# A change to a kernel

A Trainium2 kernel in raw Bass. Each change is traced through the code before it is run; then its result is given, and at the end why.

## The inputs

From the reference program:

~~~python
D_MODEL = 1024
BATCH = 1
SEQ = 1024
DEPTH = 2
DEC_BATCH = 1
DEC_SEQ = 32
PAST_LEN = 2048
CHUNK = 64
EPS = 1e-6
DH = 64
H_A = D_MODEL // (2 * DH)
A_W = H_A * DH
H_I = 8
D_I = 64
K_TOP = 256
QBLK = 64
N_BUCKETS = 32
T5_MAX_DIST = 1024
DK_B = 128
DV_B = 128
H_B = D_MODEL // (2 * DV_B)
B_KW = H_B * DK_B
B_VW = H_B * DV_B
H_C = D_MODEL // DH
C_W = H_C * DH
C_BACK = 8
C_WIN = C_BACK * CHUNK
REL_CLIP = 128
D_FF = ((-(-8 * D_MODEL // 3) + 255) // 256) * 256
N_EVEN = (DEPTH + 1) // 2
N_ODD = DEPTH // 2
EVEN_SIZES = (A_W, A_W, A_W, H_I * D_I, D_I, H_I, B_KW, B_KW, B_VW, B_VW)
EVEN_IN = sum(EVEN_SIZES)
kernel_name = "hybrid_streaming_dsa_hgrn2_chunkband"
F32 = jnp.float32
_drawn_inputs = setup_inputs
def setup_inputs(seed: int = 0) -> dict:
    key = jax.random.key(seed)
    ks = jax.random.split(key, 26)
    def nrm(k, shape, s):
        return jax.random.normal(k, shape, F32) * s
    c_buf = min(C_WIN, PAST_LEN)
    return {
        "x_prompt": nrm(ks[0], (BATCH, SEQ, D_MODEL), 1.0),
        "x_sample": nrm(ks[1], (DEC_BATCH, DEC_SEQ, D_MODEL), 1.0),
        "c_prompt": nrm(ks[2], (BATCH, D_MODEL), 1.0),
        "c_sample": nrm(ks[3], (DEC_BATCH, D_MODEL), 1.0),
        "cache_a_k": nrm(ks[4], (N_EVEN, DEC_BATCH, PAST_LEN, H_A, DH), 1.0),
        "cache_a_v": nrm(ks[5], (N_EVEN, DEC_BATCH, PAST_LEN, H_A, DH), 1.0),
        "cache_a_kidx": nrm(ks[6], (N_EVEN, DEC_BATCH, PAST_LEN, D_I), 1.0),
        "state_b": nrm(ks[7], (N_EVEN, DEC_BATCH, H_B, DK_B, DV_B), 0.5),
        "cache_c_k": nrm(ks[8], (N_ODD, DEC_BATCH, c_buf, H_C, DH), 1.0),
        "cache_c_v": nrm(ks[9], (N_ODD, DEC_BATCH, c_buf, H_C, DH), 1.0),
        "w_ada": nrm(ks[10], (DEPTH, D_MODEL, 6 * D_MODEL), 0.3 * D_MODEL ** -0.5),
        "b_ada": nrm(ks[11], (DEPTH, 6 * D_MODEL), 0.02),
        "norm_mix": 1.0 + nrm(ks[12], (DEPTH, D_MODEL), 0.05),
        "norm_ffn": 1.0 + nrm(ks[13], (DEPTH, D_MODEL), 0.05),
        "norm_final": 1.0 + nrm(ks[14], (D_MODEL,), 0.05),
        "w_in_even": nrm(ks[15], (N_EVEN, D_MODEL, EVEN_IN), D_MODEL ** -0.5),
        "w_out_even": nrm(ks[16], (N_EVEN, A_W + B_VW, D_MODEL), (A_W + B_VW) ** -0.5),
        "t5_table": nrm(ks[17], (N_BUCKETS, H_A), 0.5),
        "lb_logits": nrm(ks[18], (N_EVEN + 1, B_KW), 0.5),
        "norm_b_out": 1.0 + nrm(ks[19], (N_EVEN, B_VW), 0.05),
        "w_in_odd": nrm(ks[20], (N_ODD, D_MODEL, 3 * C_W), D_MODEL ** -0.5),
        "w_out_odd": nrm(ks[21], (N_ODD, C_W, D_MODEL), C_W ** -0.5),
        "rel_table_c": nrm(ks[22], (N_ODD, 2 * REL_CLIP + 1, H_C), 0.5),
        "w_ffn_gate": nrm(ks[23], (DEPTH, D_MODEL, D_FF), D_MODEL ** -0.5),
        "w_ffn_up": nrm(ks[24], (DEPTH, D_MODEL, D_FF), D_MODEL ** -0.5),
        "w_ffn_down": nrm(ks[25], (DEPTH, D_FF, D_MODEL), D_FF ** -0.5),
    }
def setup_inputs(seed=0):
    import zlib
    import numpy as np
    out = dict(_drawn_inputs(seed))
    spreads = {}
    factors = {'cache_a_k': 5.438,
     'cache_a_v': 4.295,
     'cache_a_kidx': 4.522,
     'cache_c_k': 5.286,
     'cache_c_v': 4.239,
     'norm_ffn': 4.753,
     't5_table': 8.0,
     'norm_b_out': 8.0,
     'rel_table_c': 7.034}
    for name, (base, spread) in spreads.items():
        noise = np.random.default_rng([zlib.crc32(name.encode()), seed]).standard_normal(out[name].shape)
        drawn = base * np.exp(spread * noise) if base else spread * noise
        out[name] = __import__('jax').numpy.asarray(drawn.astype(out[name].dtype))
    for name, factor in factors.items():
        out[name] = (out[name] * factor).astype(out[name].dtype)
    return out
~~~

## The kernel

This version passes the check below. Parts that the changes do not touch are left out, as marked.

~~~python
import math
from contextlib import ExitStack
import numpy as np
import concourse.bass as bass
from concourse import mybir
F32 = mybir.dt.float32
I32 = mybir.dt.int32
I16 = mybir.dt.int16
BF16 = mybir.dt.bfloat16
F32R = mybir.dt.float32r
ACT = mybir.ActivationFunctionType
ALU = mybir.AluOpType
AX_X = mybir.AxisListType.X
P = 128
# ... lines 15 to 17 left out
S = 32
# ... lines 19 to 21 left out
DH = 64
HA = 8
HC = 16
HB = 4
# ... lines 26 to 30 left out
TILES = T // P
THIRD = N // 3
# ... lines 33 to 45 left out
class Tools:
    def __init__(self, nc):
        self.nc, self.stack, self.sems = nc, ExitStack(), []
    def sb(self, name, shape, dt=F32):
        return self.stack.enter_context(self.nc.sbuf_tensor(name, shape, dt))
    def ps(self, name, shape, dt=F32):
        return self.stack.enter_context(self.nc.psum_tensor(name, shape, dt))
    def sem(self, name):
        self.sems.append(self.nc.alloc_semaphore(name))
        return self.sems[-1]
# ... lines 56 to 76 left out
        last = passes(pe, out, *sides, start=k == 0, stop=k == len(blocks) - 1)
# ... lines 78 to 89 left out
TOK_WIDE = 256
TOK_TILES = [(lo, min(lo + P, N)) for lo in range(0, N, P)]
BLOCK, HALF, KH = N // 4, N // 2, KD // 2
# ... lines 93 to 106 left out
RING, RING_WIDE = 6, 8
# ... lines 108 to 163 left out
        self.step = {at: s for s, at in enumerate(steps)}
# ... lines 165 to 167 left out
        self.bank, self.free_after, self.read_no, self.copy_no = {}, {}, {}, {}
# ... lines 169 to 206 left out
        self.place, self.before, held, narrow, wide = [], [], {}, 0, 0
# ... lines 208 to 228 left out
class TrunkPlaces:
    def __init__(self, base, top):
        sums, kept, raw, ring = 2 * 4 * KH * P, 6 * 4 * HALF, 2 * 8 * KD * P, RING * 8 * KH * P
        after = base + 14 * QUAD
# ... lines 233 to 268 left out
def trunk_phase(nc, io, l, x, c, places, early, mix_stored, next_pair=None, samples_stored=None):
    last = l == 1
# ... lines 271 to 276 left out
    with Tools(nc) as m:
# ... lines 278 to 280 left out
        SUM_AT, KEPT_AT = places.sums - base, places.kept - base
# ... lines 282 to 316 left out
        rstd = [at(f"rstd{b}", [P, THIRD], F32, KEPT_AT + 4 * THIRD * (5 + b)) for b in range(2)]
# ... lines 318 to 363 left out
        def slot(u, i):
# ... lines 365 to 434 left out
        def place_free(eng, p, early=False):
# ... lines 436 to 530 left out
        def _(sp):
            def weights(u):
# ... lines 533 to 536 left out
                for a in range(2):
# ... lines 538 to 541 left out
                    elif kind == "tok":
                        half = slice(a * KD // 2, (a + 1) * KD // 2)
                        to, of = divmod(TOK_WIDE * j, 512)
# ... lines 545 to 697 left out
        def _(pe):
# ... lines 699 to 763 left out
            def up_products(f):
                u, b, n = UP_FIRST + f, f % 2, f // 2
                o, before = (f - 1) % 2, (f - 1) // 2
# ... lines 767 to 792 left out
            def bank_free(u, t):
                before = plan.free_after[u, t]
# ... lines 795 to 807 left out
            def seventh(u, product):
# ... lines 809 to 816 left out
                for b in range(2):
                    for k in range(2):
                        of = slice(P * (2 * side + k), P * (2 * side + k) + P)
# ... lines 820 to 1194 left out
        def _(dve):
# ... lines 1196 to 1345 left out
            def seventh_residual(u, product):
                j, bank = units[u][1], pair[plan.bank[u, product]]
# ... lines 1348 to 1420 left out
            def scale(k, t):
# ... lines 1422 to 1528 left out
def choosing(m, score, mask_sample_dram, room):
    rows = [(P, score_offset(i), P * (i + 1)) for i in range(2, TILES)] + [(S, SAMPLE_AT, SAMPLE_KEYS)]
    R = len(rows)
    least, flip, trial, keep = (m.sb(f"choose_{x}", [P, R], I32) for x in ("least", "flip", "trial", "keep"))
# ... lines 1533 to 1542 left out
        for j, (p, at, width) in enumerate(rows):
# ... lines 1544 to 1576 left out
        for j, (p, at, width) in enumerate(rows):
# ... lines 1578 to 1642 left out
def front_phase(nc, io, moving, low_at, score, c, next_pair):
    plan = FrontPlan()
    units, steps = plan.units, plan.steps
    with Tools(nc) as m:
# ... lines 1647 to 1668 left out
        turned, w_scaled = m.sem("f_turned"), m.sem("f_w_scaled")
# ... lines 1670 to 1692 left out
        rstd = ki_low
# ... lines 1694 to 1708 left out
        def _(sp):
            def weights(u):
# ... lines 1711 to 1714 left out
                if kind == "tok":
                    at, of = divmod(TOK_WIDE * what, 512)
# ... lines 1717 to 1936 left out
        def _(act):
            def relus(n):
# ... lines 1939 to 1942 left out
                act.activation(relu[n % 2][0:rows, :, 0:wide], dots[n % 2][0:rows, :, 0:wide], ACT.Relu,
                               scale=DH ** -0.5).then_inc(relu_ready, 1)
# ... lines 1945 to 2055 left out
        def _(dve):
# ... lines 2057 to 2105 left out
            dve.wait_ge(turned, 1)
# ... lines 2107 to 2112 left out
            for n, (i, rows, pair, src, lo, wide, at) in enumerate(plan.index):
                dve.wait_ge(relu_ready, n + 1)
                out = score[0:rows, at:at + wide]
                for hd in range(2):
                    by = w_index[0:rows, i, 2 * pair + hd:2 * pair + hd + 1]
                    if pair == hd == 0:
                        dve.tensor_scalar(out, relu[n % 2][0:rows, hd, 0:wide], by, None, ALU.mult).then_inc(scored, 1)
                    else:
                        dve.wait_ge(scored, 2 * n + hd if hd else 2 * first[at] + 2)
                        dve.scalar_tensor_tensor(out=out, in0=relu[n % 2][0:rows, hd, 0:wide], scalar=by, in1=out,
                                                 op0=ALU.mult, op1=ALU.add).then_inc(scored, 1)
# ... lines 2124 to 2137 left out
        self.after = after
        self.quads = [(lo, min(lo + 4, self.blocks)) for lo in range(0, self.blocks, 4)]
class FirstPair:
    def __init__(self, m, name, z, q0, k0, skew, width, at):
        nc = m.nc
        self.at, self.end = at, at + 8 * width + 8 * T
# ... lines 2144 to 2147 left out
        self.landed = m.sem(f"{name}_first")
# ... lines 2149 to 2155 left out
def attention_phase(nc, name, io, z, q0, k0, vt, v0, skew, width, heads, back, mask, side, ident, mix, first, s_stored, last_stored,
# ... lines 2157 to 2211 left out
    with Tools(nc) as m:
# ... lines 2213 to 2215 left out
        def sb(tile, shape):
            for n, (at, end) in enumerate(sorted(places)):
                if nc.sbuf_base <= at < nc.sbuf_base + 4 * math.prod(shape[1:]):
                    m.sb(f"{name}_kept_free{n}", [P, (end - nc.sbuf_base) // 4])
            return m.sb(tile, shape)
# ... lines 2221 to 2235 left out
        turn = [m.ps(f"{name}_turn{b}", [P, 512]) for b in range(2)]
# ... lines 2237 to 2256 left out
        prob_ready, turned, act_copied, dve_copied = (m.sem(f"{name}_{x}") for x in ("prob", "turned", "act_copied", "dve_copied"))
        inv_ready, out_done, finished, weighed = (m.sem(f"{name}_{x}") for x in ("inv", "out", "finished", "weighed"))
# ... lines 2259 to 2264 left out
        def values_done(eng, s):
            if tile(s) is not None:
                eng.wait_ge(out_done, tile(s) + 1)
            elif group(s) is not None:
                eng.wait_ge(turned, value_no[group(s)] + 1)
# ... lines 2270 to 2278 left out
        def _(sp):
# ... lines 2280 to 2294 left out
            def side_loads(g):
# ... lines 2296 to 2299 left out
                if g >= own_sides:
                    sp.wait_ge(turned, value_no[g - own_sides] + 1)
# ... lines 2302 to 2325 left out
            for g in range(pairs):
# ... lines 2327 to 2333 left out
                if g < pairs - 1:
                    sp.wait_ge(finished, 2 * (g + 1))
# ... lines 2336 to 2339 left out
            for half in range(2):
                sp.wait_ge(finished, 2 * pairs - 1 + half)
# ... lines 2342 to 2353 left out
        def _(pool):
# ... lines 2355 to 2357 left out
            def side_mask(piece):
                g, part = divmod(piece, 4)
# ... lines 2360 to 2371 left out
            def weigh(u):
                n, s = keys[units[u][1]], step_of["tile", u]
                pool.wait_ge(inv_ready, u + 1)
                for hd in range(2):
                    own = prob_of(s, hd)[:, 0:n]
                    pool.tensor_scalar(own, own, inv[:, 2 * u + hd:2 * u + hd + 1], 1.0, ALU.mult, ALU.mult).then_inc(weighed, 1)
# ... lines 2378 to 2408 left out
        def _(pe):
# ... lines 2410 to 2424 left out
            def turns(s, j):
# ... lines 2426 to 2438 left out
                last.then_inc(turned, 1)
            def values(s):
# ... lines 2441 to 2446 left out
                if u >= 8 and u % 4 == 0:
                    pe.wait_ge(finished, u // 4 - 1)
                at, bank = P * (u % 4), out[u // 4 % 2]
# ... lines 2450 to 2455 left out
            def spread_inverse(quad):
# ... lines 2457 to 2464 left out
                last.then_inc(turned, 1)
            def side_scores(s):
# ... lines 2467 to 2479 left out
                if side.tail:
# ... lines 2481 to 2485 left out
                    last.then_inc(turned, 1)
            def side_turns(s, j):
# ... lines 2488 to 2495 left out
                last.then_inc(turned, 1)
            def side_values(s):
# ... lines 2498 to 2511 left out
                last.then_inc(turned, 1)
            def side_turn_out(g):
                n = side_out_no[g]
                wait_copies(pe, max(n - 1, value_no[g] + 1))
                pe.transpose(turn[n % 2][0:DH, 0:P], s_o[g % 2][:], ident[:]).then_inc(turned, 1)
# ... lines 2517 to 2534 left out
        def _(dve):
            def logit(s, hd):
# ... lines 2537 to 2546 left out
                if s >= 3:
                    dve.wait_ge(turned, last_turn[s - 3] + 1)
# ... lines 2549 to 2551 left out
            def copy(s, j):
# ... lines 2553 to 2557 left out
                dve.wait_ge(turned, n + 1)
                values_done(dve, s - 2)
                dve.tensor_copy(probT[s % 2][:, cols], turn[n % 2][:, 0:cols.stop - cols.start]).then_inc(dve_copied, 1)
# ... lines 2561 to 2563 left out
            def finish(quad):
                g, part = divmod(quad, 2)
# ... lines 2566 to 2569 left out
                if mask is None:
                    dve.tensor_copy(oT[b][:, 512 * part:512 * part + 512], out[quad % 2][:]).then_inc(finished, 1)
                    return
                dve.wait_ge(act_copied, act_no[spread_no[quad] + 1])
                dve.tensor_tensor(oT[b][:, 512 * part:512 * part + 512], out[quad % 2][:], spread[quad % 2][:], ALU.mult
                                  ).then_inc(finished, 1)
            def side_logit(s, p):
                g = group(s)
                lo, hi = side.pieces[p]
                if p == 0:
                    if mask is not None:
                        dve.wait_ge(s_masked, 4 * G)
                        if g:
                            dve.wait_ge(turned, last_turn[step_of["side", g - 1]] + 1)
                    else:
                        dve.wait_ge(s_bias_in[g], 64)
                        if s >= 3:
                            dve.wait_ge(turned, last_turn[s - 3] + 1)
# ... lines 2588 to 2590 left out
            def side_tail(g):
                n = tail_no[g]
                dve.wait_ge(turned, n + 1)
# ... lines 2594 to 2602 left out
            def side_copy(s, j):
                n = turn_no[s, j]
                lo, hi = quads[j]
                dve.wait_ge(turned, n + 1)
# ... lines 2607 to 2609 left out
                else:
                    if group(s):
                        dve.wait_ge(turned, value_no[group(s) - 1] + 1)
                    done = dve.tensor_copy(s_tail[:], turn[n % 2][0:S, 0:P])
                done.then_inc(dve_copied, 1)
            def side_scale(g):
# ... lines 2616 to 2619 left out
                dve.wait_ge(turned, n + 1)
                if g >= 2:
                    dve.wait_ge(turned, side_out_no[g - 2] + 1)
                dve.tensor_scalar(s_o[g % 2][:], turn[n % 2][:, 0:DH], s_inv[:, g:g + 1], None, ALU.mult).then_inc(dve_copied, 1)
# ... lines 2624 to 2665 left out
        def _(act):
# ... lines 2667 to 2673 left out
            def copy(s, j):
# ... lines 2675 to 2679 left out
                act.wait_ge(turned, n + 1)
                values_done(act, s - 2)
                act.activation(probT[s % 2][:, cols], turn[n % 2][:, 0:cols.stop - cols.start], ACT.Copy).then_inc(act_copied, 1)
            def copy_spread(quad):
                n = spread_no[quad]
                act.wait_ge(turned, n + 1)
                if quad >= 2:
                    act.wait_ge(finished, quad - 1)
                act.activation(spread[quad % 2][:], turn[n % 2][:], ACT.Copy).then_inc(act_copied, 1)
# ... lines 2689 to 2692 left out
            def side_copy(s, j):
                n = turn_no[s, j]
                lo, hi = quads[j]
                act.wait_ge(turned, n + 1)
# ... lines 2697 to 2699 left out
                else:
                    if group(s):
                        act.wait_ge(turned, value_no[group(s) - 1] + 1)
                    done = act.activation(s_tail[:], turn[n % 2][0:S, 0:P], ACT.Copy)
                done.then_inc(act_copied, 1)
            def side_out(g):
                n = side_out_no[g]
                act.wait_ge(turned, n + 1)
                if g >= 2:
                    act.wait_ge(s_stored[g % 2], 32 * (g // 2))
                act.activation(s_oT[g % 2][:], turn[n % 2][0:DH, 0:P], ACT.Copy).then_inc(act_copied, 1)
# ... lines 2711 to 2738 left out
LEVELS = 7
SMALL = 5
ROUNDS = 3
ROUND = 3 * P
class RecurrenceHead:
    def __init__(self, m, io, c, score_at):
        nc = self.nc = m.nc
        at, self.io, self.c = nc.sbuf_base, io, c
# ... lines 2747 to 2757 left out
        self.lb_in, self.f_in, self.q_in, self.small_in, self.lb_steps, self.f_sig, self.q_sigmoid, self.f_done, self.gain_step = (
            m.sem(f"hg_{x}") for x in ("lb_in", "f0_in", "q0_in", "small_in", "lb", "f0_sig", "q0_sigmoid", "f0", "gain"))
    def loads(self, sp):
        sp.dma_start(self.lb[:], self.io["lb"]).then_inc(self.lb_in, 16)
        sp.dma_start(self.f[:], self.io["z0"][FB:FB + HB, :, 0:ROUND].rearrange("c p n -> p c n")).then_inc(self.f_in, 16)
        sp.dma_start(self.gnorm[:], self.io["norm_b"]).then_inc(self.small_in, 16)
        for b in range(4):
            own = slice(32 * b, 32 * b + 32)
            sp.dma_start(self.masks[own, 0, :], self.io["hg_masks"][own, LEVELS, own]).then_inc(self.small_in, 16)
            sp.dma_start(self.masks[own, 1:, :], self.io["hg_masks"][own, 0:SMALL, own]).then_inc(self.small_in, 16)
    def query_load(self, sp):
        sp.dma_start(self.q[:], self.io["z0"][QB:QB + HB, :, 0:ROUND].rearrange("c p n -> p c n")).then_inc(self.q_in, 16)
# ... lines 2770 to 2780 left out
    def bounds(self, dve):
# ... lines 2782 to 2787 left out
        dve.tensor_tensor(lbt[:, 1, :], lbt[:, 1, :], lbt[:, 0, :], ALU.mult).then_inc(self.lb_steps, 1)
        dve.wait_ge(self.lb_steps, 6)
        dve.tensor_scalar(lbt[:, 2, :], lbt[:, 1, :], -1.0, 1.0, ALU.mult, ALU.add).then_inc(self.lb_steps, 1)
# ... lines 2791 to 2796 left out
    def decays(self, dve):
        dve.wait_ge(self.f_sig, 1)
        dve.wait_ge(self.lb_steps, 7)
        for hd in range(HB):
            dve.tensor_scalar(self.f[:, hd], self.f[:, hd], self.lbt[:, 2, hd:hd + 1], self.lbt[:, 1, hd:hd + 1],
                              ALU.mult, ALU.add).then_inc(self.f_done, 1)
    def queries(self, dve):
        dve.wait_ge(self.q_sigmoid, 1)
        dve.tensor_tensor(self.q[:], self.q[:], self.q_sig[:], ALU.mult).then_inc(self.f_done, 1)
    def gains(self, dve):
# ... lines 2807 to 2810 left out
        for n in (1, 2, 3):
            dve.tensor_tensor(c.gains[:, n], c.gains[:, n], c.norms[:, n].unsqueeze(2).to_broadcast([P, KD, 2]), ALU.mult)
class RecurrenceInputs:
    def __init__(self, m):
        m.sb("hg_q0_place", [P, HB, ROUND])
        self.f, self.q = ([m.sb(f"hg_{x}{n}", [P, HB, ROUND]) for n in range(1, ROUNDS)] for x in "fq")
        self.v = m.sb("hg_v", [P, TILES + 1, HB * P])
        self.gate = m.sb("hg_gate", [P, HB, N])
        self.state = [m.sb(f"hg_state{b}", [P, HB, P]) for b in range(2)]
        self.state_in, self.v_first_in, self.v_in, self.gate_in = (m.sem(f"hg_{x}_in") for x in ("state", "v_first", "v", "gate"))
        self.f_in, self.q_in = ([m.sem(f"hg_{x}_in{n}") for n in range(1, ROUNDS)] for x in "fq")
    def loads(self, sp, io):
        for side, first, own, landed in ((self.f, FB, self.f_in, None), (self.q, QB, self.q_in, self.f_in[1])):
            for n in range(1, ROUNDS):
                lo, hi = ROUND * n, min(ROUND * n + ROUND, N)
# ... lines 2826 to 2834 left out
        sp.dma_start(self.gate[:], io["z0"][GB:GB + HB].rearrange("c p n -> p c n")).then_inc(self.gate_in, 16)
        sp.wait_ge(self.gate_in, 16)
        sp.dma_start(self.v[:, 3:TILES, :], v_of[:, 3:TILES, :]).then_inc(self.v_in, 16)
        sp.dma_start(self.v[0:S, TILES, :], io["zt0"][T:N, 512:1024]).then_inc(self.v_in, 16)
# ... lines 2839 to 2851 stand in the diff
        kT = [m.sb(f"hg_kT{b}", [P, HB * P]) for b in range(2)]
        junk = [m.sb(f"hg_junk{b}", [P, HB, P]) for b in range(2)]
        o = [m.sb(f"hg_o{b}", [P, HB, P]) for b in range(2)]
        rstd = m.sb("hg_rstd", [P, TILES + 1, HB])
        eps = m.sb("hg_eps", [P, 1])
        root_first = m.sb("hg_root_first", [P, 1])
        ring = [[m.ps(f"hg_ring{b}{pr}", [P, 512]) for pr in range(2)] for b in range(2)]
        kT_ps, dS, out, turn = (m.ps(f"hg_{x}_ps", [P, 512]) for x in ("kT", "dS", "out", "turn"))
        f_sig, f_done, q_done, gate_silu, gate_done = (
            m.sem(f"hg_{x}") for x in ("sig", "f", "q", "gate_silu", "gate"))
        f_pad, q_pad, v_pad, state_zero, near_zero, att_zero, eps_set = (
# ... lines 2863 to 2868 stand in the diff
        squared, root, inverse, o_scaled, o_turned, finished = (
            m.sem(f"hg_{x}") for x in ("squared", "root", "inverse", "o", "o_turned", "finished"))
        stored = m.sem("hg_stored")
# ... lines 2872 to 2878 stand in the diff
            if lv == 0:
                return f[n][:, heads, :]
            return prod[n % 2][lv - 1][:, heads, :]
        def block_totals(n, lv, pr, side):
# ... lines 2883 to 2889 stand in the diff
            return 2 * ((SMALL + 1) * n + slot) + pr + 1
        def tiles_at(n, at, offset):
            j, left = divmod(at - offset, 4)
            return [3 * n + j] if 0 <= n < ROUNDS - 1 and left == 0 and 0 <= j < 3 else []
        tile_at = list(range(TILES - 1)) + [TILES, TILES - 1]
        SWAPPED = TILES - 1
        def bank(name, p):
            main, spare = {"kT": (kT_ps, ring[0][0]), "out": (out, ring[0][1]), "dS": (dS, ring[1][0]), "turn": (turn, ring[1][1])}[name]
# ... lines 2898 to 2903 stand in the diff
                    eng.wait_ge(placed_mid, 4 * ROUNDS)
# ... lines 2905 to 2910 stand in the diff
                return
            before = p - 1 if p < SWAPPED else p - 2
            if before < 0:
                return
            if name == "kT":
                eng.wait_ge(kT_copied, before + 1)
# ... lines 2917 to 2923 stand in the diff
        def _(sp):
            own.loads(sp, io)
            for n in range(ROUNDS - 1):
                lo = ROUND * n
                sp.wait_ge(finished, 3 * n + 3)
                if n == 1:
                    sp.wait_ge(stored, 16)
                    ahead.mix_load(sp)
                sp.dma_start(mix[HB:2 * HB, :, lo:lo + ROUND].rearrange("c p n -> p c n"), gate[:, :, lo:lo + ROUND]
# ... lines 2933 to 2939 left out
            sp.dma_start(io["state_s"].rearrange("h k v -> k h v"), state[1][:]).then_inc(stored, 16)
            sp.wait_ge(state_ready, (TILES + 1) * HB)
            sp.dma_start(io["state_p"].rearrange("h k v -> k h v"), state[0][:]).then_inc(stored, 16)
            sp.wait_ge(finished, TILES + 1)
            lo = ROUND * (ROUNDS - 1)
            sp.dma_start(mix[HB:2 * HB, :, lo:N].rearrange("c p n -> p c n"), gate[:, :, lo:N]).then_inc(tail_stored, 16)
            sp.wait_ge(stored, 16 * (ROUNDS + 1))
            ahead.mix_done(sp)
        @block.gpsimd
        def _(pool):
            def complement(n, pr):
                if n:
# ... lines 2952 to 2965 stand in the diff
            for i in range(AHEAD):
                ahead.split(pool, i)
            ahead.done(pool)
        @block.vector
        def _(dve):
# ... lines 2971 to 2976 stand in the diff
                dve.wait_ge(pairs_done, slot_no(n, slot, pr))
                if n >= 2:
                    dve.wait_ge(placed_near, 4 * (n - 1))
                dve.wait_ge(near_zero, 2)
                bank = ring[slot % 2][pr]
                mask = masks[:, slot, :].bitcast(I32).unsqueeze(1).to_broadcast([P, 6, 32])
                dve.copy_predicated(near[n % 2][:, 6 * pr:6 * pr + 6, :], mask,
# ... lines 2984 to 2994 stand in the diff
                n, j = divmod(t, 3)
                dve.wait_ge(dS_done, p + 1)
                dve.wait_ge(out_done, p + 1)
                if t == 0:
                    dve.wait_ge(state_zero, 1)
                for hd in range(HB):
                    dve.scalar_tensor_tensor(out=state[s][:, hd, :], in0=state[s][:, hd, :],
                                             scalar=prod[n % 2][LEVELS - 1][:, hd, j:j + 1],
                                             in1=bank("dS", p)[:, P * hd:P * hd + P],
                                             op0=ALU.mult, op1=ALU.add).then_inc(state_ready, 1)
                if p < TILES:
                    dve.wait_ge(state_ready, HB * (p + 1))
            def inverse_roots(p):
                dve.wait_ge(root, p + 1)
                dve.reciprocal(rstd[:, p, :], rstd[:, p, :]).then_inc(inverse, 1)
            def finish(p):
# ... lines 3011 to 3014 left out
                dve.tensor_tensor(gate[:, :, lo:hi], bank("turn", p)[:].rearrange("p (h n) -> p h n", h=HB)[:, :, 0:hi - lo],
                                  gate[:, :, lo:hi], ALU.mult).then_inc(finished, 1)
            def place_late():
                n = ROUNDS - 1
                dve.wait_ge(out_done, 3 * (n - 1))
                dve.wait_ge(att_zero, 2)
                dve.wait_ge(masked, masked_no(n, SMALL, 1))
                for tiles in (slice(0, 1), slice(1, 3)):
                    for b in range(4):
# ... lines 3024 to 3030 stand in the diff
                if n == ROUNDS - 1:
                    dve.wait_ge(f_pad, 1)
# ... lines 3033 to 3044 stand in the diff
                    for t in tiles_at(n - 1, at, 3):
                        state_update(t)
                    for t in tiles_at(n - 1, at, 5):
                        inverse_roots(t)
# ... lines 3049 to 3061 left out
        def _(act):
            def fill(tile, value):
                shape = tile.shape
                source = c.ones[0:shape[0], 0:shape[2]].unsqueeze(1).to_broadcast(list(shape))
                return act.activation(tile, source, ACT.Copy, scale=value)
# ... lines 3067 to 3070 left out
            def clear():
                fill(state[0][:], 0.0).then_inc(state_zero, 1)
                fill(f[ROUNDS - 1][:, :, N - ROUND * (ROUNDS - 1):], 1.0).then_inc(f_pad, 1)
                fill(q[ROUNDS - 1][:, :, N - ROUND * (ROUNDS - 1):], 0.0).then_inc(q_pad, 1)
                for rows in (slice(32, 64), slice(64, P)):
                    fill(v[rows, TILES, :].rearrange("p (a n) -> p a n", a=HB), 0.0).then_inc(v_pad, 1)
            def silus(n):
                width = min(ROUND, N - ROUND * n)
                act.wait_ge(own.q_in[n - 1], 16)
                act.activation(q[n][:, :, 0:width], q[n][:, :, 0:width], ACT.Silu).then_inc(q_done, 1)
            for n in range(1, ROUNDS):
                width = min(ROUND, N - ROUND * n)
# ... lines 3083 to 3085 left out
                for hd in range(HB):
                    act.activation(f[n][:, hd, 0:width], f[n][:, hd, 0:width], ACT.Identity, bias=bounds[:, 1, hd:hd + 1],
                                   scale=bounds[:, 2, hd:hd + 1]).then_inc(f_done, 1)
                if n == 1:
                    clear()
            for n in range(1, ROUNDS):
                silus(n)
            def gate_silus():
                act.wait_ge(own.gate_in, 16)
                act.activation(gate[:], gate[:], ACT.Silu).then_inc(gate_silu, 1)
                act.wait_ge(eps_set, 1)
                act.activation(root_first[:], eps[:], ACT.Sqrt)
            def gate_scale(hd):
                act.wait_ge(gate_silu, 1)
                act.activation(gate[:, hd, :], gate[:, hd, :], ACT.Copy, scale=head.gnorm[:, hd:hd + 1]).then_inc(gate_done, 1)
            act.wait_ge(att_zero, 2)
            def place(n):
                if n >= 2:
                    act.wait_ge(out_done, 3 * (n - 1))
                for pr in range(2):
                    heads = slice(6 * pr, 6 * pr + 6)
                    act.wait_ge(pairs_done, slot_no(n, SMALL + 1, pr))
                    for b in (0, 2):
                        own_rows = slice(32 * b, 32 * b + 32)
                        act.activation(att[n % 2][own_rows, heads, 32 * b + 32:32 * b + 64],
                                       ring[(SMALL + 1) % 2][pr][own_rows, 0:192].rearrange("p (a m) -> p a m", m=32), ACT.Copy
                                       ).then_inc(placed_mid, 1)
                for pr in range(2):
                    heads = slice(6 * pr, 6 * pr + 6)
                    act.wait_ge(pairs_done, slot_no(n, SMALL + 2, pr))
                    act.activation(att[n % 2][0:64, heads, 64:128],
                                   ring[(SMALL + 2) % 2][pr][0:64, 0:384].rearrange("p (a m) -> p a m", m=64), ACT.Copy
                                   ).then_inc(placed_far, 1)
                if n == ROUNDS - 1:
                    return
                act.wait_ge(masked, masked_no(n, SMALL, 1))
                for b in range(4):
                    own_rows = slice(32 * b, 32 * b + 32)
                    act.activation(att[n % 2][own_rows, :, 32 * b:32 * b + 32], near[n % 2][own_rows], ACT.Copy
                                   ).then_inc(placed_near, 1)
            def turned_keys(p):
                act.wait_ge(kT_turned, p + 1)
                if p >= 2:
                    act.wait_ge(dS_done, p - 1)
                act.activation(kT[p % 2][:], bank("kT", p)[:], ACT.Copy).then_inc(kT_copied, 1)
            def squares(p):
                act.wait_ge(out_done, p + 1)
# ... lines 3133 to 3139 stand in the diff
            def scaled(p):
                act.wait_ge(inverse, p + 1)
# ... lines 3142 to 3163 stand in the diff
            turned_keys(TILES - 1)
            squares(TILES - 2)
            turned_keys(TILES)
            scaled(TILES - 2)
            squares(TILES - 1)
            scaled(TILES - 1)
            squares(TILES)
            scaled(TILES)
        @block.tensor
# ... lines 3173 to 3186 stand in the diff
                    pe.wait_ge(placed_mid, 4 * (n - 1) + 2 * pr + 2)
                elif n:
                    pe.wait_ge(placed_far, 2 * (n - 1) + pr + 1)
                bank = ring[slot % 2][pr]
# ... lines 3191 to 3211 stand in the diff
                n = t // 3
                for pr in range(2):
# ... lines 3214 to 3220 stand in the diff
                pe.wait_ge(kT_copied, p + 1)
                if p == 0:
                    pe.wait_ge(own.v_first_in, 16)
                elif p == 3:
                    pe.wait_ge(own.v_in, 32)
                    pe.wait_ge(v_pad, 2)
                bank_free(pe, "dS", p)
                for hd in range(HB):
                    last = pe.matmul(bank("dS", p)[:, P * hd:P * hd + P], kT[p % 2][:, P * hd:P * hd + P], v[:, t, P * hd:P * hd + P],
                                     start=True, stop=True)
                last.then_inc(dS_done, 1)
            def values(p, heads):
# ... lines 3233 to 3237 left out
                if n < ROUNDS - 1:
# ... lines 3239 to 3241 left out
                for pr in range(2):
                    pe.wait_ge(r_ready, step_no(n, LEVELS, pr))
# ... lines 3244 to 3246 left out
                    pe.wait_ge(own.state_in, 16)
                elif p == TILES:
                    pe.wait_ge(state_ready, HB * (p - 1))
                else:
# ... lines 3251 to 3259 stand in the diff
                pe.wait_ge(o_scaled, HB * p + HB)
                bank_free(pe, "turn", p)
                for hd in range(HB):
                    last = pe.transpose(bank("turn", p)[:, P * hd:P * hd + P], o[p % 2][:, hd, :], c.ident[:])
                last.then_inc(o_turned, 1)
            first_heads, last_heads = range(HB // 2), range(HB // 2, HB)
            for n in range(ROUNDS):
# ... lines 3267 to 3270 left out
                for at in range(LAST):
                    lv, pr = divmod(at, 2)
                    if lv < LEVELS:
                        pairs(n, lv + 1, pr)
# ... lines 3275 to 3297 left out
class Constants:
    def __init__(self, m):
# ... lines 3300 to 3304 left out
        self.ident = m.sb("ident", [P, P])
        self.ones = m.sb("ones", [P, P])
def build_program(nc, io):
# ... lines 3308 to 3318 left out
    with Tools(nc) as m:
        c = Constants(m)
        heads = []
# ... lines 3322 to 3325 left out
        def first_pair(*of):
            firsts.append(FirstPair(*of))
            return firsts[-1]
        def recurrence_head(tools, tensors):
            heads.append(RecurrenceHead(tools, tensors, c, score_at))
            return heads[0]
        score_at = nc.sbuf_base
        with Tools(nc) as s:
# ... lines 3334 to 3338 left out
            attention_phase(nc, "pa", io, io["z0"], QA, KA, io["zt0"], 0, io["skew_a"], T, HA, None, score,
                            SampleSide(io["ka_past"], io["va_past"], PAST, io["skew_s"], SKEW_S, S - 1, io["mask_s"], [15, 31]),
                            c.ident, io["mix0"], firsts[-1], samples_stored[0], tiles_stored[0], early=recurrence_head)
# ... lines 3342 to 3437 left out
~~~

## The check

Each version is built for the chip and then run in the instruction-level simulator with its race detector on. The run must end, and the outputs must be finite and agree with the reference within bounds. A version can fail by a data race, a semaphore race, a deadlock, NaN or inf, wrong values, a read of memory that it has not written, or a refusal by the build. The simulator fills memory that was never written with NaN and refuses most reads of bytes that still belong to an earlier tile.

## Change 1, to the kernel above

~~~diff
--- before.py
+++ after.py
@@ -2839,13 +2839,12 @@
         sp.dma_start(self.state[1][:], io["state_in"].rearrange("h k v -> k h v")).then_inc(self.state_in, 16)
 def recurrence(nc, io, c, head, mix, next_weights, samples_stored, tiles_stored, tail_stored):
     SLOTS = SMALL + 3
-    STEPS = LEVELS + 1
     LAST = 2 * LEVELS + 1
     with Tools(nc) as m:
         own = RecurrenceInputs(m)
         v, gate, state = own.v, own.gate, own.state
         f, q, bounds, masks = [head.f] + own.f, [head.q] + own.q, head.lbt, head.masks
-        k, r = m.sb("hg_k", [P, HB, ROUNDS * ROUND]), m.sb("hg_r", [P, HB, ROUNDS * ROUND])
+        k, r = ([m.sb(f"hg_{x}{n}", [P, HB, ROUND]) for n in range(ROUNDS)] for x in "kr")
         prod = [[m.sb(f"hg_prod{b}{lv}", [P, HB, ROUND >> lv]) for lv in range(1, LEVELS + 1)] for b in range(2)]
         near = [m.sb(f"hg_near{b}", [P, 12, 32]) for b in range(2)]
         att = [m.sb(f"hg_att{b}", [P, 12, P]) for b in range(2)]
@@ -2863,6 +2862,7 @@
             m.sem(f"hg_{x}") for x in ("f_pad", "q_pad", "v_pad", "state_zero", "near_zero", "att_zero", "eps"))
         r_ready, k_ready, prod_ready, pairs_done, masked = (
             m.sem(f"hg_{x}") for x in ("r", "k", "prod", "pairs", "masked"))
+        r_first, k_first, prod_first = (m.sem(f"hg_{x}_first") for x in ("r", "k", "prod"))
         placed_mid, placed_far, placed_near, placed_late = (m.sem(f"hg_placed_{x}") for x in ("mid", "far", "near", "late"))
         kT_turned, kT_copied, dS_done, out_done, state_ready = (
             m.sem(f"hg_{x}") for x in ("kT_turned", "kT", "dS", "out", "state"))
@@ -2872,7 +2872,7 @@
         ahead = next_weights(m)
         block = m.block()
         def part(tile, n, pr):
-            return tile[:, 2 * pr:2 * pr + 2, ROUND * n:ROUND * n + ROUND]
+            return tile[n][:, 2 * pr:2 * pr + 2, :]
         def sides(view, lv, side):
             return view.rearrange("p h (b s m) -> p h b s m", s=2, m=1 << lv)[:, :, :, side, :]
         def totals(n, lv, heads):
@@ -2883,7 +2883,14 @@
             view = totals(n, lv, slice(2 * pr, 2 * pr + 2)).rearrange("p h (b s) -> p h b s", s=2)[:, :, :, side]
             return view.unsqueeze(3).to_broadcast([P, 2, ROUND >> lv + 1, 1 << lv])
         def step_no(n, step, pr):
-            return 2 * (STEPS * n + step) + pr + 1
+            return 2 * (LEVELS * n + step - 1) + pr + 1
+        def products_ready(eng, n, lv):
+            if lv == 1:
+                eng.wait_ge(prod_first, n + 1)
+            elif lv:
+                eng.wait_ge(prod_ready, (LEVELS - 1) * n + lv - 1)
+        def first_no(n, pr):
+            return 2 * n + pr + 1
         def slot_no(n, slot, pr):
             return 2 * (SLOTS * n + slot) + pr + 1
         def masked_no(n, slot, pr):
@@ -2898,6 +2905,10 @@
             if name == "out" and p == TILES:
                 return ring[0][0]
             return spare if p == SWAPPED else main
+        def out_of(p, hd):
+            if p % 2 and p != SWAPPED:
+                return ring[hd // 2][hd % 2][:, 512 - P:512]
+            return bank("out", p)[:, P * hd:P * hd + P]
         def bank_free(eng, name, p):
             if p == SWAPPED:
                 if name in ("kT", "out"):
@@ -2905,6 +2916,7 @@
                 else:
                     eng.wait_ge(placed_far, 2 * ROUNDS)
                 eng.wait_ge(masked, masked_no(ROUNDS - 1, SMALL, 1))
+                eng.wait_ge(o_scaled, HB * (SWAPPED - 1))
                 return
             if name == "out" and p == TILES:
                 eng.wait_ge(kT_copied, SWAPPED + 1)
@@ -2917,7 +2929,8 @@
             elif name == "dS":
                 eng.wait_ge(state_ready, HB * (before + 1))
             elif name == "out":
-                eng.wait_ge(o_scaled, HB * (before + 1))
+                if p >= 2:
+                    eng.wait_ge(o_scaled, HB * (p - 1))
             else:
                 eng.wait_ge(finished, before + 1)
         @block.sync
@@ -2952,14 +2965,21 @@
                     pool.wait_ge(f_done, HB * (n - 1) + 2 * pr + 2)
                     pool.wait_ge(f_pad, 1)
                 pool.tensor_scalar(part(k, n, pr), totals(n, 0, slice(2 * pr, 2 * pr + 2)), -1.0, 1.0, ALU.mult, ALU.add
-                                   ).then_inc(k_ready, 1)
+                                   ).then_inc(k_first, 1)
+            for pr in range(2):
+                complement(0, pr)
             for n in range(ROUNDS):
-                for pr in range(2):
-                    complement(n, pr)
+                if n > 1:
+                    for pr in range(2):
+                        complement(n, pr)
                 for lv in range(LEVELS):
-                    if lv:
-                        pool.wait_ge(prod_ready, LEVELS * n + lv)
+                    if n == 0 and lv == LEVELS - 1:
+                        for pr in range(2):
+                            complement(1, pr)
+                    products_ready(pool, n, lv)
                     for pr in range(2):
+                        if lv == 0:
+                            pool.wait_ge(k_first, first_no(n, pr))
                         pool.wait_ge(pairs_done, slot_no(n, lv + 1, pr))
                         own_side = sides(part(k, n, pr), lv, 0)
                         pool.tensor_tensor(own_side, own_side, block_totals(n, lv, pr, 1), ALU.mult).then_inc(k_ready, 1)
@@ -2971,6 +2991,8 @@
             dve.memset(eps[:], EPS).then_inc(eps_set, 1)
             def rise(n, lv, pr):
                 dve.wait_ge(pairs_done, slot_no(n, lv + 1, pr))
+                if lv == 0:
+                    dve.wait_ge(r_first, first_no(n, pr))
                 own_side = sides(part(r, n, pr), lv, 1)
                 dve.tensor_tensor(own_side, own_side, block_totals(n, lv, pr, 0), ALU.mult).then_inc(r_ready, 1)
             def choose_pairs(n, slot, pr):
@@ -2984,11 +3006,10 @@
                                     bank[:, 0:192].rearrange("p (a m) -> p a m", m=32)
                                     ).then_inc(masked, 1)
             def join(n, lv):
-                if lv:
-                    dve.wait_ge(prod_ready, LEVELS * n + lv)
+                products_ready(dve, n, lv)
                 view = totals(n, lv, slice(0, HB)).rearrange("p h (b s) -> p h b s", s=2)
                 dve.tensor_tensor(totals(n, lv + 1, slice(0, HB)), view[:, :, :, 0], view[:, :, :, 1], ALU.mult
-                                  ).then_inc(prod_ready, 1)
+                                  ).then_inc(prod_ready if lv else prod_first, 1)
             def state_update(p):
                 t = tile_at[p]
                 s = t // TILES
@@ -3024,7 +3045,7 @@
                         own_rows = slice(32 * b, 32 * b + 32)
                         dve.tensor_copy(att[n % 2][own_rows, :, 32 * b:32 * b + 32].rearrange("p (h j) m -> p h j m", j=3)[:, :, tiles],
                                         near[n % 2][own_rows].rearrange("p (h j) m -> p h j m", j=3)[:, :, tiles]).then_inc(placed_late, 1)
-            for n in range(ROUNDS):
+            def begin(n):
                 if n:
                     dve.wait_ge(f_done, HB * n)
                     dve.wait_ge(q_done, n)
@@ -3033,12 +3054,22 @@
                     dve.wait_ge(q_pad, 1)
                 for pr in range(2):
                     heads = slice(2 * pr, 2 * pr + 2)
-                    dve.tensor_tensor(part(r, n, pr), q[n][:, heads, :], f[n][:, heads, :], ALU.mult).then_inc(r_ready, 1)
+                    dve.tensor_tensor(part(r, n, pr), q[n][:, heads, :], f[n][:, heads, :], ALU.mult).then_inc(r_first, 1)
+            begin(0)
+            join(0, 0)
+            for n in range(ROUNDS):
+                if n > 1:
+                    begin(n)
+                    join(n, 0)
                 for at in range(LAST):
                     lv, pr = divmod(at, 2)
+                    if n == 0 and at == 2 * (LEVELS - 1):
+                        begin(1)
                     if lv < LEVELS:
-                        if pr == 0:
+                        if pr == 0 and lv:
                             join(n, lv)
+                        if n == 0 and at == 2 * (LEVELS - 1):
+                            join(1, 0)
                         rise(n, lv, pr)
                         if lv <= SMALL:
                             choose_pairs(n, lv, pr)
@@ -3133,7 +3164,7 @@
                 for hd in range(HB):
                     if p >= 2:
                         act.wait_ge(squared, HB * (p - 2) + hd + 1)
-                    act.activation(junk[p % 2][:, hd, :], bank("out", p)[:, P * hd:P * hd + P], ACT.Square,
+                    act.activation(junk[p % 2][:, hd, :], out_of(p, hd), ACT.Square,
                                    accum_out=rstd[:, p, hd:hd + 1]).then_inc(squared, 1)
                 act.wait_ge(squared, HB * p + HB)
                 act.activation(rstd[:, p, :], rstd[:, p, :], ACT.Sqrt, bias=eps[:, 0:1], scale=1.0 / P).then_inc(root, 1)
@@ -3142,22 +3173,23 @@
                 if p >= 2:
                     act.wait_ge(o_turned, p - 1)
                 for hd in range(HB):
-                    act.activation(o[p % 2][:, hd, :], bank("out", p)[:, P * hd:P * hd + P], ACT.Copy, scale=rstd[:, p, hd:hd + 1]
+                    act.activation(o[p % 2][:, hd, :], out_of(p, hd), ACT.Copy, scale=rstd[:, p, hd:hd + 1]
                                    ).then_inc(o_scaled, 1)
             for n in range(ROUNDS):
+                if n == 1:
+                    gate_silus()
                 for at in range(LAST):
                     if at >= 3:
                         for t in tiles_at(n - 1, at, -1):
                             turned_keys(t)
-                    if n == 1 and at < HB:
-                        gate_scale(at)
                     for t in tiles_at(n - 1, at, 3):
                         squares(t)
                     for t in tiles_at(n - 1, at, 5):
                         scaled(t)
+                    if n == 1 and at in (0, 5):
+                        for hd in (range(HB // 2) if at == 0 else range(HB // 2, HB)):
+                            gate_scale(hd)
                 place(n)
-                if n == 0:
-                    gate_silus()
                 if n + 1 < ROUNDS:
                     turned_keys(3 * n)
             turned_keys(TILES - 2)
@@ -3173,14 +3205,18 @@
         def _(pe):
             def pairs(n, slot, pr):
                 step = max(slot - 1, 0)
-                pe.wait_ge(k_ready, step_no(n, step, pr))
+                if step:
+                    pe.wait_ge(k_ready, step_no(n, step, pr))
+                    pe.wait_ge(r_ready, step_no(n, step, pr))
+                else:
+                    pe.wait_ge(k_first, first_no(n, pr))
                 if slot == 0:
                     if n:
                         pe.wait_ge(q_done, n)
                     if n == ROUNDS - 1:
                         pe.wait_ge(q_pad, 1)
-                else:
-                    pe.wait_ge(r_ready, step_no(n, step, pr))
+                elif slot == 1:
+                    pe.wait_ge(r_first, first_no(n, pr))
                 if slot >= 2:
                     pe.wait_ge(masked, masked_no(n, slot - 2, pr))
                 elif n and slot == 0:
@@ -3191,21 +3227,21 @@
                 for hl in range(2):
                     hd = 2 * pr + hl
                     for j in range(3):
-                        at, tile = 3 * hl + j, ROUND * n + P * j
+                        at, tile = 3 * hl + j, P * j
                         if slot <= SMALL:
                             for b in range(4):
                                 tok = slice(tile + 32 * b, tile + 32 * b + 32)
                                 of = slice(P * j + 32 * b, P * j + 32 * b + 32)
-                                last = pe.matmul(bank[32 * b:32 * b + 32, 32 * at:32 * at + 32], k[:, hd, tok],
-                                                 r[:, hd, tok] if slot else q[n][:, hd, of], start=True, stop=True)
+                                last = pe.matmul(bank[32 * b:32 * b + 32, 32 * at:32 * at + 32], k[n][:, hd, tok],
+                                                 r[n][:, hd, tok] if slot else q[n][:, hd, of], start=True, stop=True)
                         elif slot == SMALL + 1:
                             for b in (0, 2):
                                 tok = tile + 32 * b
-                                last = pe.matmul(bank[32 * b:32 * b + 32, 32 * at:32 * at + 32], k[:, hd, tok:tok + 32],
-                                                 r[:, hd, tok + 32:tok + 64], start=True, stop=True)
+                                last = pe.matmul(bank[32 * b:32 * b + 32, 32 * at:32 * at + 32], k[n][:, hd, tok:tok + 32],
+                                                 r[n][:, hd, tok + 32:tok + 64], start=True, stop=True)
                         else:
-                            last = pe.matmul(bank[0:64, 64 * at:64 * at + 64], k[:, hd, tile:tile + 64],
-                                             r[:, hd, tile + 64:tile + P], start=True, stop=True)
+                            last = pe.matmul(bank[0:64, 64 * at:64 * at + 64], k[n][:, hd, tile:tile + 64],
+                                             r[n][:, hd, tile + 64:tile + P], start=True, stop=True)
                 last.then_inc(pairs_done, 1)
             def turn_keys(p):
                 t = tile_at[p]
@@ -3214,7 +3250,7 @@
                     pe.wait_ge(k_ready, step_no(n, LEVELS, pr))
                 bank_free(pe, "kT", p)
                 for hd in range(HB):
-                    last = pe.transpose(bank("kT", p)[:, P * hd:P * hd + P], k[:, hd, P * t:P * t + P], c.ident[:])
+                    last = pe.transpose(bank("kT", p)[:, P * hd:P * hd + P], k[n][:, hd, P * (t % 3):P * (t % 3) + P], c.ident[:])
                 last.then_inc(kT_turned, 1)
             def updates(p):
                 t = tile_at[p]
@@ -3251,9 +3287,9 @@
                     pe.wait_ge(state_ready, HB * p)
                 bank_free(pe, "out", p)
                 for hd in heads:
-                    own_out = bank("out", p)[:, P * hd:P * hd + P]
+                    own_out = out_of(p, hd)
                     pe.matmul(own_out, att[n % 2][:, 3 * hd + j, :], v[:, t, P * hd:P * hd + P], start=True, stop=False)
-                    last = pe.matmul(own_out, r[:, hd, P * t:P * t + P], state[s][:, hd, :], start=False, stop=True)
+                    last = pe.matmul(own_out, r[n][:, hd, P * j:P * j + P], state[s][:, hd, :], start=False, stop=True)
                 if heads[-1] == HB - 1:
                     last.then_inc(out_done, 1)
             def turn_out(p):
~~~

### Trace

1. The diff in order.
 - `STEPS` goes. `k`, `r` become three tiles each of `[P, HB, ROUND]`.
 - New semaphores `r_first`, `k_first`, `prod_first`.
 - `part` indexes `tile[n]`; `step_no` is renumbered; `products_ready` and `first_no` appear.
 - `out_of` puts odd `p` (except 7) in columns 384:512 of the four ring banks. `bank_free` gains an `o_scaled` wait for `SWAPPED`, and "out" waits one tile less.
 - Pool hoists `complement(1)` to level 6 of round 0.
 - DVE hoists `begin(1)` and `join(1, 0)`; `rise` waits `r_first`; `join` splits its increments.
 - ACT reads `out_of`, and moves `gate_silus` and `gate_scale`.
 - PE: `pairs`, `turn_keys` and `values` use per-round tiles and the new waits.

2. Space and indices. Before: 4 * 1152 floats per partition for each of `k`, `r`. After: 3 * 4 * 384 = 4608 floats, the same. `turn_keys` for t = 8 has n = 2 and takes columns 256:384 of `k[2]`; the old address 1024 is 768 + 256. In `values`, `P * j` with j = 2 names the same tokens. The indexing agrees.

3. Do the step counts match? `rise(n, lv, pr)` is increment 2(7n + lv) + pr + 1. A reader at step lv + 1 waits `2 * (LEVELS * n + step - 1) + pr + 1`, the same number: n = 0, lv = 0, pr = 0 gives 1; n = 1, lv = 3, pr = 1 gives 22; n = 2, lv = 6, pr = 1 gives 42, the total. `k_ready` counts alike. `r_first` and `k_first` give 2n + pr + 1 and end at 6. Slots 0 and 1 have step 0, and wait `k_first`, slot 1 also `r_first`. Every wait has its own producer.

4. Products. `join(n, 0)` raises `prod_first` to n + 1, which level 1 waits for. Levels 1 to 6 raise `prod_ready` to 6n + lv, and level lv waits 6n + lv - 1: for n = 1, lv = 2 that is 7, the increment of `join(1, 1)`. Level 0 reads `f[n]`, for n > 0 covered by `f_done` and, for the padding, `f_pad` in `begin` and `complement`. `join(1, 0)` writes `prod[1][0]`, unused until then. `join(2, 0)` rewrites `prod[0][0]` after `rise(1, 6)` waited for `pairs_done`, which follows PE's waits on round 0's last `k_ready`; Pool has finished with it.

5. Is `prod[n % 2][6]` still ordered before `state_update`? Earlier, `join(n+1, 1)` waited past it; now the wait at level 1 is on `prod_first`. `rise(n, 6, 1)` is issued on DVE after `join(n, 6)`, and its `r_ready` is needed by `values`, whose `out_done` gates `state_update`. VectorE is strict FIFO, and the last round already rested on this chain, having no later join. It holds.

6. Deadlock in the hoists? At n = 0, at = 12, `begin(1)` waits `f_done` 4 and `q_done` 1. ACT issues both before it waits `att_zero`, and neither needs round 0's products. Pool's `complement(1)` needs `f_done` and `f_pad`, from the same early ACT stretch. No cycle.

7. Gate moves. `gate_silus` now follows `turned_keys(0)`; it waits for a load and `eps_set`. Heads 0, 1 scale at at = 0, heads 2, 3 at at = 5 after `scaled(0)`. `finish(0)` reads the "turn" bank, which needs `scaled(0)`, so the gates only follow what it needs already. The opening lines of `finish` are left out, but the printed order makes no cycle.

8. Bytes of the new outputs. Pair slots 0 to 6 write columns 0:192, slot 7 columns 0:384; `out_of` for p = 1, 3, 5 takes 384:512. No byte overlaps. p = 3 waits `o_scaled` 8, so tile 1 is read; p = 5 waits 16; p = 6 waits 20, so tile 4 is read. The spares of p = 7 cover whole ring banks and wait `o_scaled` 24, so tile 5 is read. p = 8 waits `kT_copied` 8, behind that. Reuse of bytes is covered.

9. Written bits. A pair product with `start=True` clears bits in the ring bank, the new columns' too. The two matmuls of `values` for a head are adjacent on PE, the second accumulating onto bits the first has just set; nothing comes between. The values stay right.

10. Banks rather than bytes. The Trainium skill's page "PSUM — Partial Sum Buffer" says two engines on one bank and quadrant collide even at disjoint columns, and that PSUM must be guarded by bank. So: is ACT's read of the new columns ordered against PE's pair products in the same bank? Take p = 1, in round 1. ACT runs `squares(1)` at at = 7 after `out_done` 2. Head 2 reads `ring[1][0][:, 384:512]`. PE, after `values(1, last_heads)`, goes on with pairs of round 1. `pairs(1, 5, 0)` writes `ring[1][0]` and waits for `k_ready`, `r_ready` and `masked_no(1, 3, 0)`. None comes from `squares` or `scaled`. The only waits on `o_scaled` are for p = 3's output, `turn_out` and `SWAPPED`. All four ring banks are read by ACT, eight activations per odd tile counting `scaled`, while PE rotates through those banks.

11. The DVE side. `choose_pairs(n, slot, pr)` reads `ring[slot % 2][pr]`, columns 0:192, on all partitions. `values(1, ...)` writes the same bank from PE; its `bank_free(pe, "out", 1)` now waits for nothing, since p < 2. A wait for `masked` of the newest slot is not among its printed lines; lines 3233 to 3246 are partly left out and predate the ring outputs. ACT's read also meets DVE's read of the ring bank, a pairing the skill counts as a collision too.

12. Did the earlier version keep banks apart? For positions 0 to 6 its "out" lay in `out_ps` alone, and the ring was passed on through `masked`, `placed_mid` and `placed_far`. The spares were taken after those and `kT_copied`. The sharing of a bank between live data of different engines is new.

13. Weighing. Counters, indices, space, byte reuse, written bits and the hoists close. What stays open is one bank accessed by ACT and PE, and by DVE and PE, with no order, on every odd tile 1, 3, 5; long ACT reads make an overlap in time near certain. If bank conflicts are tested, the first fault is met around tile 1 in round 1. If the detector compared bytes only, the version would pass, the riskiest access being `squares(1)` in columns 384:512. The forecast is a race by PSUM bank conflict.

Verdict before the run: it fails with a data race (chance of passing: 36 in 100).

### Result

The version failed with a data race.

~~~text
PsumBankConflict: PSUM bank conflict (core 0): PE WRITE(hg_ring00) and the earlier DVE READ(hg_ring00) both use PSUM bank 0, partitions 0-31, and nothing orders them: the earlier instruction is DVE instruction #929 and engine PE is only synchronized with DVE instructions through #926.
Prior Instruction I-9485 : DVE CopyPredicated wait:S[hg_near_zero]>=2 out=[dt.float32@hg_near1_set:[[384, 128], [1, 192]]] in=[dt.int32@hg_masks_6701_set+64:[[192, 128], [0, 6], [1, 32]], dt.float32@hg_ring00_set:[[512, 128], [1, 192]]]  update:S[hg_masked]++1
Current Instruction I-10627 :  PE Matmult wait:S[hg_state]>=4 out=[dt.float32@hg_ring00_set+384:[[512, 128], [1, 128]]] in=[dt.float32@hg_v_set+512:[[4608, 128], [1, 128]], dt.float32@hg_att0_set+128:[[1536, 128], [1, 128]]] start_tensor_calc=True stop_tensor_calc=False tile_size=(128, 128) tile_position=(0, 0) 
~~~

## Trying a fix

Step 11 found this fault: PE's `values(1, ...)` Matmult writes `hg_ring00` at column 384 while DVE's `CopyPredicated` #929 (PE is synchronized through #926) reads bank 0. Step 10 names its ACT counterpart. Odd outputs need banks free of pair products.

~~~diff
--- before.py
+++ after.py
@@ -2902,11 +2902,10 @@
         SWAPPED = TILES - 1
         def bank(name, p):
-            main, spare = {"kT": (kT_ps, ring[0][0]), "out": (out, ring[0][1]), "dS": (dS, ring[1][0]), "turn": (turn, ring[1][1])}[name]
+            held = (out, turn)[p % 2]
+            main, spare = {"kT": (kT_ps, ring[0][0]), "out": (held, ring[0][1]), "dS": (dS, ring[1][0]), "turn": (held, ring[1][1])}[name]
             if name == "out" and p == TILES:
                 return ring[0][0]
             return spare if p == SWAPPED else main
         def out_of(p, hd):
-            if p % 2 and p != SWAPPED:
-                return ring[hd // 2][hd % 2][:, 512 - P:512]
             return bank("out", p)[:, P * hd:P * hd + P]
         def bank_free(eng, name, p):
@@ -2917,5 +2916,4 @@
                     eng.wait_ge(placed_far, 2 * ROUNDS)
                 eng.wait_ge(masked, masked_no(ROUNDS - 1, SMALL, 1))
-                eng.wait_ge(o_scaled, HB * (SWAPPED - 1))
                 return
             if name == "out" and p == TILES:
@@ -2931,5 +2929,5 @@
             elif name == "out":
                 if p >= 2:
-                    eng.wait_ge(o_scaled, HB * (p - 1))
+                    eng.wait_ge(finished, p - 1)
             else:
                 eng.wait_ge(finished, before + 1)
~~~

Outputs still alternate, between the `out` and `turn` banks. Tile p is turned into its own bank once `o_scaled` shows it was read, and tile p + 2 waits for `finished` p + 1, so PE, ACT and DVE take turns; the ring holds only pairs again. PSUM stays at eight banks. The risk is a deadlock if left-out lines place `turn_out(p - 2)` or `finish(p - 2)` after `values(p)`; the printed offsets 3 and 5 make that unlikely. Chance of passing: 80 in 100.

The patched version passed the check.

The run confirms that the bank conflict is gone and that no left-out line makes the feared deadlock; the patched version was not run on a chip. It cures the fault and still puts even and odd outputs in different banks: up to position 6 these are the two banks `out` and `turn`, outside the ring. It gives up an overlap: `values(p)`, p = 2 to 6, waits for `finish(p - 2)`, not `scaled(p - 2)`. "the ring holds only pairs again" is false: positions 7 and 8 still use it. The dropped `SWAPPED` wait was not tested alone.

## Why change 1 failed

The rule goes by bank and quadrant, not by bytes: the message applies it, and the Trainium skill's "PSUM — Partial Sum Buffer" states it. Before the change, the outputs of positions 0 to 6 lay in one bank outside the ring, which kept these accesses apart.

On a chip the same page measured `PSUM_COLLISION` for a TensorE write with a VectorE read, disjoint columns included, with colliding readers mostly getting wrong data. This kernel on a chip: not run.

The trace in hindsight. The forecast was right. Step 10 brought in the bank rule, and step 11 named the reported kind of pair, including the empty `bank_free` at p = 1.

A claim of step 10 is false: "The only waits on `o_scaled` are for p = 3's output, `turn_out` and `SWAPPED`". The wait `HB * (p - 1)` stands for every p from 2 to 6, as step 8 itself uses.

Step 11 leaned on left-out lines. The message settles it: no sufficient wait hides there. It also settles step 13's doubt whether bytes or banks are compared. Step 7 leaned on left-out lines too, and the passing run shows no deadlock from the gate moves.

Step 10's second fault, ACT's reads of the ring columns against pair products, was not reported. The patched version lacks it, since `bank("out", p)` gives a ring bank only for the last two positions.

To carry over. When an output moves into spare columns of a PSUM bank in live use, check that every access by another engine to that bank and quadrant is ordered with it; disjoint columns and byte-reuse waits do not suffice.
